# A change to a kernel

A Trainium2 kernel in raw Bass. Each change is traced through the code before it is run; then its result is given, and at the end why.

## The inputs

From the reference program:

~~~python
D_MODEL = 1024
BATCH = 1
SEQ = 256
DEPTH = 2
HEAD_DIM = 64
BRANCH_WIDTH = D_MODEL // 2
MIX_WIDTH = 2 * BRANCH_WIDTH
IN_WIDTH = 4 * MIX_WIDTH
N_HEADS_A = BRANCH_WIDTH // (2 * HEAD_DIM)
N_HEADS_B = BRANCH_WIDTH // HEAD_DIM
N_HEADS_C = BRANCH_WIDTH // HEAD_DIM
N_HEADS_D = BRANCH_WIDTH // HEAD_DIM
DIL_PAIRS = ((128, 1), (512, 4), (2048, 16))
MOBA_BLOCK = 256
MOBA_TOPK = 3
MOBA_CHUNK = 32
Q_BLOCK = 128
N_EVEN = (DEPTH + 1) // 2
N_ODD = DEPTH // 2
EPS = 1e-6
NEG_INF = -1e30
kernel_name = 'hybrid_diff_dilated_moba_stickbreak'
_drawn_inputs = setup_inputs
def setup_inputs(seed: int = 0) -> dict:
    key = jax.random.key(seed)
    ks = jax.random.split(key, 15)
    f32 = jnp.float32
    def nrm(k, shape, sd):
        return jax.random.normal(k, shape, f32) * sd
    return {
        'x': nrm(ks[0], (BATCH, SEQ, D_MODEL), 1.0),
        'c': nrm(ks[1], (BATCH, D_MODEL), 1.0),
        'norm_w': 1.0 + nrm(ks[2], (DEPTH, D_MODEL), 0.02),
        'w_mod': nrm(ks[3], (DEPTH, D_MODEL, 3 * D_MODEL), 0.5 * D_MODEL ** -0.5),
        'b_mod': nrm(ks[4], (DEPTH, 3 * D_MODEL), 0.02),
        'w_in': nrm(ks[5], (DEPTH, D_MODEL, IN_WIDTH), D_MODEL ** -0.5),
        'w_out': nrm(ks[6], (DEPTH, MIX_WIDTH, D_MODEL), MIX_WIDTH ** -0.5),
        'a_q_norm': 1.0 + nrm(ks[7], (N_EVEN, HEAD_DIM), 0.02),
        'a_k_norm': 1.0 + nrm(ks[8], (N_EVEN, HEAD_DIM), 0.02),
        'a_lambda': nrm(ks[9], (N_EVEN, 4, HEAD_DIM), 0.1),
        'a_subln': 1.0 + nrm(ks[10], (N_EVEN, 2 * HEAD_DIM), 0.02),
        'b_q_norm': 1.0 + nrm(ks[11], (N_EVEN, HEAD_DIM), 0.02),
        'b_k_norm': 1.0 + nrm(ks[12], (N_EVEN, HEAD_DIM), 0.02),
        'c_q_norm': 1.0 + nrm(ks[13], (N_ODD, HEAD_DIM), 0.02),
        'c_k_norm': 1.0 + nrm(ks[14], (N_ODD, HEAD_DIM), 0.02),
    }
def setup_inputs(seed=0):
    import zlib
    import numpy as np
    out = dict(_drawn_inputs(seed))
    spreads = {}
    factors = {'norm_w': 8.0,
     'b_mod': 3.503,
     'a_q_norm': 8.0,
     'a_k_norm': 8.0,
     'a_lambda': 8.0,
     'a_subln': 8.0,
     'b_q_norm': 8.0,
     'b_k_norm': 8.0,
     'c_q_norm': 8.0,
     'c_k_norm': 8.0}
    for name, (base, spread) in spreads.items():
        noise = np.random.default_rng([zlib.crc32(name.encode()), seed]).standard_normal(out[name].shape)
        drawn = base * np.exp(spread * noise) if base else spread * noise
        out[name] = __import__('jax').numpy.asarray(drawn.astype(out[name].dtype))
    for name, factor in factors.items():
        out[name] = (out[name] * factor).astype(out[name].dtype)
    return out
~~~

## The kernel

This version passes the check below. Parts that the changes do not touch are left out, as marked.

~~~python
import math
from contextlib import ExitStack
import concourse.bass as bass
from concourse import mybir
F32 = mybir.dt.float32
F32R = mybir.dt.float32r
BF16 = mybir.dt.bfloat16
ALU = mybir.AluOpType
ACT = mybir.ActivationFunctionType
P = 128
D = 1024
S = 256
LAYERS = 2
KB = D // P
HD = 64
EPS = 1e-6
SCALE = HD ** -0.5
MASKED = 1e30
LAMBDA_INIT = 0.8 - 0.6 * math.exp(-0.3 * 0)
CHUNK = 512
UNIT = 256
KH = KB // 2
RAW = 6
PIECES = 3
AHEAD = 2
MAPW = 384
IN_UNITS = 16
UNITS = 20
SLOTS = 2 * UNITS
CHUNKS = UNITS // 2
ORDER = (1, 0, 2, 5, 4, 6, 3, 7)
K1, Q1, V1, K2, Q2, V2, G1, G2 = range(8)
FIRST_MAP = (11, 23)
FIRST_D = 21
TURN_LAG, PV_LAG = 2, 3
TRI_LAG, PV_LAG_D = 2, 3
GATE_AT = (26, 28, 30, 32)
SUBLN_AT = (24, 26)
MOD_AT = {(0, 2 + 3 * g // 2): divmod(g, 4) for g in range(24)}
MOD_AT.update({(1, 4 + 2 * g): divmod(24 + g, 4) for g in range(8)})
MOD_SUM_LAG = 2
MOD_SUM_AT = {(layer, h + MOD_SUM_LAG): i for (layer, h), (i, step) in MOD_AT.items() if step == 3}
MOD_PE = (3, 7)
R_C, R_NORM, R_BMOD = 0, KB, KB + LAYERS * KB
R_QK = R_BMOD + LAYERS * 3 * KB
R_SUBLN = R_QK + 6
ROWS = R_SUBLN + 1
C_ID, C_MEAN, C_HEAD, C_MEAN128, C_TRI, C_NEG = (P * i for i in range(6))
C_DIST, C_CAUSAL, C_DIL = (P * 6 + S * i for i in range(3))
C_LATE = 2 * P
CONSTS = P * 6 + S * 3
V_A, V_B, V_GATE = 0, 2 * KB, 4 * KB
V_QK = 6 * KB
V_SUBLN = V_QK + 6
V_CACT = V_SUBLN + 1
V_TMP = V_CACT + KB
V_LAM = V_TMP + 8
V_EPS = V_LAM + 8
V_N = V_EPS + 2
def work(h):
    if 0 <= h - 2 * IN_UNITS < 4:
        return IN_UNITS + h % 2, (h - 2 * IN_UNITS) // 2
    return h // 2, h % 2
def lo_first(layer, h):
    return h >= 2 * IN_UNITS or h % 2 == 1 and h < 24
def stored_at(h):
    return [h - 36] if 36 <= h < 39 else []
def done(n):
    return SLOTS * (n // UNITS) + next(h for h in range(SLOTS) if work(h) == (n % UNITS, 1)) + 1
def maps_at(layer, h, lag=0):
    out = []
    for m in range(16 if layer == 0 else 8):
        if h == FIRST_MAP[m // 8] + m % 8 + lag - (m == 15 and lag == PV_LAG):
            out.append(m)
    return out
def sticks_at(layer, h, lag=0):
    h -= lag
    return [h - FIRST_D] if layer == 1 and 0 <= h - FIRST_D < 8 else []
def head_of(layer, m):
    if layer == 0 and m < 8:
        return m // 2 if m % 2 else None
    return m - 4 if layer == 0 else 12 + m
def normed(layer, u):
    return u < IN_UNITS and u // 2 in ((K1, Q1, K2, Q2) if layer == 0 else (K1, Q1))
def norms():
    out = []
    for layer in range(LAYERS):
        out.append((layer, -1, "rms", 0))
        for h in range(SLOTS):
            if h % 2 and h >= 3 and normed(layer, (h - 3) // 2):
                out.append((layer, h, "unit", (h - 3) // 2))
            if layer == 0 and h in SUBLN_AT:
                out.append((layer, h, "subln", SUBLN_AT.index(h)))
    return out
NORMS = norms()
def norm_at(layer, h):
    return [(j, kind, i) for j, (la, hh, kind, i) in enumerate(NORMS) if (la, hh) == (layer, h)]
def freed_by_vector(n):
    u = n % UNITS
    return u // 2 in (G1, G2) or u >= IN_UNITS
def frees(n, vector):
    return sum(freed_by_vector(i) == vector for i in range(n + 1))
SQUARED = [sum(kind != "rms" for _, _, kind, _ in NORMS[:j + 1]) for j in range(len(NORMS))]
UNIT_NORMS = [j for j, (_, _, kind, _) in enumerate(NORMS) if kind == "unit"]
def turned_by(layer, m):
    return m // 2 + 1 if layer == 0 and m < 8 else (m - 3 if layer == 0 else 13 + m)
def slope(layer, m):
    if layer == 0 and m < 8:
        return 2.0 ** (-8.0 * (m // 2 + 1) / 4)
    return 2.0 ** (-(m % 8 + 1))
def program(nc, x, w_mod, w_in, w_out, a_lambda, vectors, consts, out):
    with ExitStack() as ctx:
        def sb(name, shape, dt=F32):
            return ctx.enter_context(nc.sbuf_tensor(name, shape, dt))
        def bank(name):
            return ctx.enter_context(nc.psum_tensor(name, [P, 512], F32))
        def sem(name):
            return ctx.enter_context(nc.semaphore(name))
        raw = sb("raw", [P, RAW, KH, CHUNK])
        w_hi = sb("w_hi", [P, PIECES, KH, UNIT], F32R)
        w_lo = sb("w_lo", [P, PIECES, KH, UNIT], F32R)
        h_hi = sb("h_hi", [P, KB, S], F32R)
        h_lo = sb("h_lo", [P, KB, S], F32R)
        y_hi = sb("y_hi", [P, KB, S], F32R)
        y_lo = sb("y_lo", [P, KB, S], F32R)
        xT = sb("xT", [P, KB, S])
        y = sb("y", [P, KB, S])
        gates = sb("gates", [P, KB, S])
        kT = sb("kT", [P, 2, 4, S])
        qZ = sb("qZ", [P, 2, 8, S])
        val = sb("val", [P, 2, 2, CHUNK])
        n_raw = sb("n_raw", [P, 2, 512])
        n_sq = sb("n_sq", [P, 512])
        part_hi = sb("part_hi", [P, 2 * MAPW], F32R)
# ... lines 135 to 159 left out
        out_tok = x_tok
        proj = [bank("proj0"), bank("proj1")]
        sumsq = bank("sumsq")
        score = [bank("score0"), bank("score1"), bank("turned")]
# ... lines 164 to 167 left out
        def bank_of(n):
            u = n % UNITS
            return sumsq if u == IN_UNITS + 1 else proj[u % 2 if u < IN_UNITS + 2 else u - IN_UNITS - 2]
        raw_full = [sem(f"raw_full{i}") for i in range(RAW)]
        w_first = sem("w_first")
        x_in, vec_in, lam_in = sem("x_in"), sem("vec_in"), sem("lam_in")
        cst_in, late_in = sem("cst_in"), sem("late_in")
        masks_ok = sem("masks_ok")
        exact_ok = sem("exact_ok")
        zeroed = sem("zeroed")
        cols_T, cols_ok = sem("cols_T"), sem("cols_ok")
        act_c = sem("act_c")
        vec_c = sem("vec_c")
        xT_T, xT_ok = sem("xT_T"), sem("xT_ok")
        mod_v = sem("mod_v")
        mod_pe = sem("mod_pe")
        mod_part = sem("mod_part")
        pool_step = sem("pool_step")
        mod_T = sem("mod_T")
        scale_ok = sem("scale_ok")
        mod_ok = sem("mod_ok")
        hi_done, lo_done = sem("hi_done"), sem("lo_done")
        half_done = sem("half_done")
        free_act, free_dve = sem("free_act"), sem("free_dve")
        xsq, xsum = sem("xsq"), sem("xsum")
        x_rms, x_normed = sem("x_rms"), sem("x_normed")
        h_pre, h_hi_ok, h_ok = sem("h_pre"), sem("h_hi_ok"), sem("h_ok")
        sq_full, sq_hi_ok, sq_ok = sem("sq_full"), sem("sq_hi_ok"), sem("sq_ok")
        ssq_ok = sem("ssq_ok")
        ln_ok, y0_ok, y0_sq = (sem(n) for n in ("ln_ok", "y0_ok", "y0_sq"))
        nt_ok, norm_ok = sem("nt_ok"), sem("norm_ok")
        g_step, ln_sigmoid = sem("g_step"), sem("ln_sigmoid")
        slope_ok, bias_ok = sem("slope_ok"), sem("bias_ok")
        score_ok, logit_ok, exp_ok, prob_ok = (sem(n) for n in ("score_ok", "logit_ok", "exp_ok", "prob_ok"))
        turn_ok, probsT_ok = sem("turn_ok"), sem("probsT_ok")
        pv_ok, y_raw = sem("pv_ok"), sem("y_raw")
        d_abs, d_exp, d_ln, d_sp = (sem(n) for n in ("d_abs", "d_exp", "d_ln", "d_sp"))
        sp_full_hi, sp_ok, d_tri, d_a = (sem(n) for n in ("sp_full_hi", "sp_ok", "d_tri", "d_a"))
        y_ok, y_hi_ok, y_lo_ok = sem("y_ok"), sem("y_hi_ok"), sem("y_lo_ok")
        out_T, out_ok, stored = sem("out_T"), sem("out_ok"), sem("stored")
        dve_step = sem("dve_step")
        chunks = [("mod_v", i) for i in range(4)] + [("w", 0)]
        needed = {("w", i): 4 * i - AHEAD for i in range(1, CHUNKS * LAYERS)}
        needed.update({("mod_g", i): SLOTS * layer + h for (layer, h), (i, step) in MOD_AT.items() if step == 0})
        chunks += sorted(needed, key=lambda key: (needed[key], key[0] != "w"))
        halves = [(kind, i, half) for kind, i in chunks for half in range(2)]
        place = {key: n for n, key in enumerate(halves)}
        def source(kind, i, half):
            if kind == "mod_v":
                w, col = w_mod[0], CHUNK * ((i + 2) % 4)
            elif kind == "mod_g":
                w, col = (w_mod[0], CHUNK * (4 + i)) if i < 2 else (w_mod[1], CHUNK * (i - 2))
            elif i % CHUNKS < IN_UNITS // 2:
                w, col = w_in[i // CHUNKS], CHUNK * ORDER[i % CHUNKS]
            else:
                w, col = w_out[i // CHUNKS], CHUNK * (i % CHUNKS - IN_UNITS // 2)
            return w[half * KH * P:(half + 1) * KH * P, col:col + CHUNK].rearrange("(k p) n -> p k n", p=P)
        def raw_block(kind, i, k):
            return raw[:, place[kind, i, k // KH] % RAW, k % KH, :]
        def raw_piece(piece):
            u, half = work(piece % SLOTS)
            chunk = CHUNKS * (piece // SLOTS) + u // 2
            return raw[:, place["w", chunk, half] % RAW, :, (u % 2) * UNIT:(u % 2 + 1) * UNIT]
        def wait_raw(eng, kind, i, half):
            n = place[kind, i, half]
            eng.wait_ge(raw_full[n % RAW], 16 * (n // RAW + 1))
        block = ctx.enter_context(nc.Block())
        @block.sync
        def _(sp):
            def load(n):
                if n >= RAW:
# ... lines 239 to 245 left out
                    else:
                        last = max(p for p in range(4) if work(4 * (j % CHUNKS) + p)[1] == half)
                        sp.wait_ge(lo_done, 4 * j + last + 1)
                to, whence = raw[:, n % RAW, :, :], source(*halves[n])
# ... lines 250 to 269 left out
        def _(act):
# ... lines 271 to 275 left out
            for i in range(4):
                act.wait_ge(xT_T, i + 1)
                nc.scalar.activation(xT[:, 2 * i:2 * i + 2, :], proj[i % 2][:, :], ACT.Copy).then_inc(xT_ok, 1)
            def split_hi(piece):
                if piece:
                    wait_raw(act, "w", piece // 4, work(piece % SLOTS)[1])
                else:
                    act.wait_ge(w_first, 16)
                if piece >= PIECES:
                    act.wait_ge(half_done, piece - PIECES + 1)
                nc.scalar.activation(w_hi[:, piece % PIECES, :, :], raw_piece(piece), ACT.Copy).then_inc(hi_done, 1)
            def norm_seed(j, width):
                act.wait_ge(ssq_ok, j + 1)
                if j:
                    act.wait_ge(norm_ok, j)
                nc.scalar.activation(n_y0[:, 0:width], sumsq[:, 0:width], ACT.Ln,
                                     bias=v[:, V_EPS:V_EPS + 1]).then_inc(ln_ok, 1)
                act.wait_ge(ln_ok, j + 1)
                nc.scalar.activation(n_y0[:, 0:width], n_y0[:, 0:width], ACT.Exp, scale=-0.5).then_inc(y0_ok, 1)
                act.wait_ge(y0_ok, j + 1)
                nc.scalar.activation(n_t[:, 0:width], n_y0[:, 0:width], ACT.Square).then_inc(y0_sq, 1)
            def take_unit(layer, u):
                n = UNITS * layer + u
                group, part = u // 2, u % 2
                b = proj[n % 2]
                act.wait_ge(half_done, done(n))
                if normed(layer, u):
                    r = UNIT_NORMS.index(norm_of[layer, u])
                    if r >= 2:
                        act.wait_ge(norm_ok, UNIT_NORMS[r - 2] + 1)
                    nc.scalar.activation(n_raw[:, r % 2, :], b[:, :], ACT.Copy).then_inc(free_act, 1)
                elif group in (V1, V2):
                    nc.scalar.activation(val[:, int(group == V2), :, part * UNIT:(part + 1) * UNIT],
                                         b[:, :].rearrange("p (t n) -> p t n", t=2), ACT.Copy).then_inc(free_act, 1)
                elif group == K2:
                    nc.scalar.activation(kT[:, 1, 2 * part:2 * part + 2, :],
                                         b[:, :].rearrange("p (a s) -> p a s", a=2), ACT.Copy).then_inc(free_act, 1)
                elif group == Q2:
                    act.wait_ge(zeroed, 4)
                    for odd in range(2):
                        half = slice(HD * odd, HD * odd + HD)
                        i = nc.scalar.activation(qZ[half, 1, 4 * part + odd:4 * part + 4:2, :],
                                                 b[half, :].rearrange("p (a s) -> p a s", a=2), ACT.Copy, scale=SCALE)
                    i.then_inc(free_act, 1)
                else:
                    i = 2 * (group - G1) + part
                    act.wait_ge(h_ok, KB * (layer + 1))
                    nc.scalar.activation(gates[:, 2 * i:2 * i + 2, :],
                                         b[:, :].rearrange("p (a s) -> p a s", a=2), ACT.Abs).then_inc(g_step, 1)
                    g, steps = gates[:, 2 * i:2 * i + 2, :], 4 * (4 * layer + i)
                    act.wait_ge(g_step, steps + 1)
                    nc.scalar.activation(g, g, ACT.Exp, scale=-1.0).then_inc(g_step, 1)
                    act.wait_ge(g_step, steps + 2)
                    nc.scalar.activation(g, g, ACT.Ln, bias=1.0).then_inc(g_step, 1)
            def take_gates(layer, i):
                g = gates[:, 2 * i:2 * i + 2, :]
                act.wait_ge(ln_sigmoid, 4 * layer + i + 1)
                nc.scalar.activation(g, g, ACT.Exp).then_inc(g_step, 1)
            def square_x(layer, i):
                if layer:
                    act.wait_ge(free_dve, frees(UNITS * layer - 4 + i, True))
                    act.wait_ge(y_ok, 4 * layer)
                else:
                    act.wait_ge(xT_ok, i + 1)
                nc.scalar.activation(gates[:, 2 * i:2 * i + 2, :], xT[:, 2 * i:2 * i + 2, :], ACT.Square).then_inc(xsq, 1)
            def square_hi(layer, j, kind, i):
                if j > 1:
                    act.wait_ge(ssq_ok, j)
                if kind == "unit":
                    act.wait_ge(free_act, frees(UNITS * layer + i, False))
                    src = n_raw[:, UNIT_NORMS.index(j) % 2, :]
                else:
                    act.wait_ge(y_raw, 2 * i + 2)
                    src = y[:, 2 * i:2 * i + 2, :].rearrange("p a s -> p (a s)")
                nc.scalar.activation(sq_hi, src, ACT.Square).then_inc(sq_hi_ok, 1)
            def store_x(i):
                act.wait_ge(out_T, i + 1)
                act.wait_ge(y_lo_ok, 4 * LAYERS)
                nc.scalar.activation(out_tok[:, :, i * UNIT:(i + 1) * UNIT],
                                     final[i][:, :].rearrange("p (t f) -> p t f", t=2), ACT.Copy).then_inc(out_ok, 1)
            norm_of = {(la, i): j for j, (la, _, kind, i) in enumerate(NORMS) if kind == "unit"}
            for layer in range(LAYERS):
                for i in range(4) if layer == 0 else (3,):
                    square_x(layer, i)
                norm_seed(norm_at(layer, -1)[0][0], S)
                for k in range(KB):
# ... lines 362 to 364 left out
                    act.wait_ge(mod_ok, 1)
                    nc.scalar.activation(h_hi[:, k, :], gates[:, k, :], ACT.Identity,
                                         bias=v[:, V_B + KB * layer + k:V_B + KB * layer + k + 1]).then_inc(h_hi_ok, 1)
                for h in range(SLOTS):
                    if SLOTS * layer + h + AHEAD < SLOTS * LAYERS:
                        split_hi(SLOTS * layer + h + AHEAD)
                    for j, kind, i in norm_at(layer, h + 1):
                        square_hi(layer, j, kind, i)
                    if h % 2 and h < 2 * IN_UNITS:
                        take_unit(layer, h // 2)
                    if h % 2 == 0 and 2 * G1 < h // 2 <= IN_UNITS:
                        take_gates(layer, h // 2 - 1 - 2 * G1)
                    if layer == 0 and h == 1:
                        act.wait_ge(late_in, 16)
                        nc.scalar.activation(exact[:, :, :], cst[:, C_HEAD:C_NEG + P].rearrange("p (a b) -> p a b", a=4),
                                             ACT.Copy).then_inc(exact_ok, 1)
                    for j, _, _ in norm_at(layer, h):
                        norm_seed(j, 512)
                    for m in maps_at(layer, h, TURN_LAG):
                        t = head_of(layer, m)
                        if t is not None:
                            act.wait_ge(turn_ok, t + 1)
                            if t >= 2:
                                act.wait_ge(pv_ok, t - 1)
                            nc.scalar.activation(probsT[:, t % 2, 0:MAPW], turned[:, 0:MAPW], ACT.Copy).then_inc(probsT_ok, 1)
                    for m in maps_at(layer, h, PV_LAG):
                        t = head_of(layer, m)
                        if t is not None and (layer == 0 and m < 8 or m % 2):
                            blk = m // 2
                            act.wait_ge(pv_ok, t + 1)
                            nc.scalar.activation(y[:, blk, :], mixed[:, 0:S], ACT.Copy).then_inc(y_raw, 1)
                    for m in sticks_at(layer, h, TRI_LAG):
                        act.wait_ge(d_tri, m + 1)
                        act.wait_ge(pv_ok, 20 + m - 1)
                        nc.scalar.activation(probsT[:, m % 2, 0:MAPW], score[m % 3][:, 0:MAPW], ACT.Exp).then_inc(d_a, 1)
                    for m in sticks_at(layer, h, PV_LAG_D):
                        if m % 2:
                            act.wait_ge(pv_ok, 20 + m + 1)
                            nc.scalar.activation(y[:, 4 + m // 2, :], mixed[:, 0:S], ACT.Copy).then_inc(y_raw, 1)
                    for m in maps_at(layer, h):
                        M = 16 * layer + m
# ... lines 406 to 425 left out
                    if h in GATE_AT:
                        i = GATE_AT.index(h)
                        act.wait_ge(y_ok, 4 * layer + i + 1)
                        nc.scalar.activation(y_hi[:, 2 * i:2 * i + 2, :], y[:, 2 * i:2 * i + 2, :], ACT.Copy).then_inc(y_hi_ok, 1)
                    if layer == LAYERS - 1:
                        for i in stored_at(h):
# ... lines 432 to 434 left out
        def _(dve):
            steps = [0]
            def link(ins):
                steps[0] += 1
                ins.then_inc(dve_step, 1)
                dve.wait_ge(dve_step, steps[0])
            def col(i, n=1):
                return v[:, i:i + n]
# ... lines 443 to 457 left out
            link(nc.vector.reciprocal(col(V_CACT, KB), col(V_CACT, KB)))
            nc.vector.tensor_tensor(col(V_CACT, KB), col(V_CACT, KB), cols[:, R_C:R_C + KB], ALU.mult).then_inc(vec_c, 1)
            dve.wait_ge(act_c, 2)
            nc.vector.scalar_tensor_tensor(out=col(V_LAM + 4), in0=col(V_LAM + 3), scalar=-LAMBDA_INIT,
# ... lines 462 to 466 left out
            def take_scale(layer, sums):
                b = R_BMOD + 3 * KB * layer
                nw = R_NORM + KB * layer
                link(nc.vector.tensor_tensor(col(V_TMP, KB), sums, cols[:, b + KB:b + 2 * KB], ALU.add))
                link(nc.vector.scalar_tensor_tensor(out=col(V_TMP, KB), in0=col(V_TMP, KB), scalar=1.0,
                                                    in1=cols[:, nw:nw + KB], op0=ALU.add, op1=ALU.mult))
                return nc.vector.tensor_scalar_mul(col(V_A + KB * layer, KB), col(V_TMP, KB), -0.5)
            def take_shift(layer, sums):
                b = R_BMOD + 3 * KB * layer
                return nc.vector.tensor_tensor(col(V_B + KB * layer, KB), sums, cols[:, b:b + KB], ALU.add)
            def take_gate(layer):
                o = 32 * layer + 2 * KB
                b = R_BMOD + 3 * KB * layer + 2 * KB
                return nc.vector.tensor_tensor(col(V_GATE + KB * layer, KB), small[:, o:o + KB],
                                               cols[:, b:b + KB], ALU.add)
            def split_lo(piece):
                dve.wait_ge(hi_done, piece + 1)
                nc.vector.tensor_tensor(w_lo[:, piece % PIECES, :, :], raw_piece(piece),
                                        w_hi[:, piece % PIECES, :, :], ALU.subtract).then_inc(lo_done, 1)
            def refine(j, width, signal=None):
                dve.wait_ge(y0_sq, j + 1)
                nc.vector.scalar_tensor_tensor(out=n_t[:, 0:width], in0=sumsq[:, 0:width], scalar=EPS,
                                               in1=n_t[:, 0:width], op0=ALU.add, op1=ALU.mult).then_inc(nt_ok, 1)
                dve.wait_ge(nt_ok, j + 1)
                i = nc.vector.scalar_tensor_tensor(out=n_t[:, 0:width], in0=n_t[:, 0:width], scalar=-3.0,
                                                   in1=n_y0[:, 0:width], op0=ALU.add, op1=ALU.mult)
                if signal is None:
                    link(i)
                else:
                    i.then_inc(signal, 1)
# ... lines 497 to 525 left out
            def norm_unit(j, layer, u):
                refine(j, 512)
                r = UNIT_NORMS.index(j)
                grp, part = u // 6, u % 2
                is_k = u // 2 in (K1, K2)
                w = V_QK + 4 * layer + 2 * grp + is_k
                if is_k:
                    i = nc.vector.scalar_tensor_tensor(
                        out=kT[:, grp, 2 * part:2 * part + 2, :],
                        in0=n_raw[:, r % 2, :].rearrange("p (a s) -> p a s", a=2), scalar=col(w),
                        in1=n_t[:, :].rearrange("p (a s) -> p a s", a=2), op0=ALU.mult, op1=ALU.mult)
                else:
                    dve.wait_ge(zeroed, 4)
                    for odd in range(2):
                        half = slice(HD * odd, HD * odd + HD)
                        i = nc.vector.scalar_tensor_tensor(
                            out=qZ[half, grp, 4 * part + odd:4 * part + 4:2, :],
                            in0=n_raw[half, r % 2, :].rearrange("p (a s) -> p a s", a=2), scalar=v[half, w:w + 1],
                            in1=n_t[half, :].rearrange("p (a s) -> p a s", a=2), op0=ALU.mult, op1=ALU.mult)
                i.then_inc(norm_ok, 1)
            def norm_subln(j, i):
                refine(j, 512)
                nc.vector.scalar_tensor_tensor(
                    out=y[:, 2 * i:2 * i + 2, :], in0=y[:, 2 * i:2 * i + 2, :], scalar=col(V_SUBLN),
                    in1=n_t[:, :].rearrange("p (a s) -> p a s", a=2), op0=ALU.mult, op1=ALU.mult).then_inc(norm_ok, 1)
            for layer in range(LAYERS):
                if layer:
                    refine(norm_at(layer, -1)[0][0], S)
                for k in range(KB + 1):
                    if layer == 0 and k == KH:
                        split_lo(1)
                    if layer and k < KB:
                        nc.vector.scalar_tensor_tensor(
                            out=gates[:, k, :], in0=xT[:, k, :], scalar=col(V_A + KB * layer + k),
                            in1=n_t[:, 0:S], op0=ALU.mult, op1=ALU.mult).then_inc(h_pre, 1)
                    if k:
                        dve.wait_ge(h_hi_ok, KB * layer + k)
                        nc.vector.scalar_tensor_tensor(
                            out=h_lo[:, k - 1, :], in0=gates[:, k - 1, :], scalar=col(V_B + KB * layer + k - 1),
                            in1=h_hi[:, k - 1, :], op0=ALU.add, op1=ALU.subtract).then_inc(h_ok, 1)
                dve.wait_ge(h_ok, KB * (layer + 1))
                nc.vector.tensor_copy(col(V_TMP), col(V_EPS)).then_inc(norm_ok, 1)
                if layer:
                    nc.vector.tensor_scalar_mul(mask_id[:, :], ident, MASKED)
                    nc.vector.tensor_copy(mask_tri[:, :], tri).then_inc(masks_ok, 1)
                for h in range(SLOTS):
                    u = h // 2
                    n = UNITS * layer + u
                    for j, kind, i in norm_at(layer, h - 1) if h else []:
                        if kind == "unit":
                            norm_unit(j, layer, i)
                        else:
                            norm_subln(j, i)
                    if lo_first(layer, h) and SLOTS * layer + h + AHEAD < SLOTS * LAYERS:
                        split_lo(SLOTS * layer + h + AHEAD)
                    if h % 2 == 0 and 2 * G1 < u <= IN_UNITS:
                        i = u - 1 - 2 * G1
                        g = gates[:, 2 * i:2 * i + 2, :]
                        dve.wait_ge(g_step, 4 * (4 * layer + i) + 4)
                        nc.vector.tensor_tensor(g, proj[(n - 1) % 2][:, :].rearrange("p (a s) -> p a s", a=2), g,
                                                ALU.mult).then_inc(free_dve, 1)
                        dve.wait_ge(free_dve, frees(n - 1, True))
                    if h >= 2 * IN_UNITS and work(h)[1]:
                        i = work(h)[0] - IN_UNITS
                        dve.wait_ge(half_done, SLOTS * layer + h + 1)
                        for fb in range(2):
                            k = 2 * i + fb
                            s = nc.vector.scalar_tensor_tensor(
                                out=xT[:, k, :], in0=bank_of(UNITS * layer + IN_UNITS + i)[:, fb * S:(fb + 1) * S],
                                scalar=col(V_GATE + KB * layer + k), in1=xT[:, k, :], op0=ALU.mult, op1=ALU.add)
                        s.then_inc(free_dve, 1)
                    for m in maps_at(layer, h):
                        M = 16 * layer + m
                        dve.wait_ge(score_ok, M + 1)
                        dve.wait_ge(bias_ok, M + 1)
                        if M >= 2:
                            dve.wait_ge(exp_ok, M - 1)
                        for tile, (cs, bs) in enumerate(((slice(0, P), slice(P, S)), (slice(P, MAPW), slice(0, S)))):
                            i = nc.vector.tensor_tensor_reduce(
                                out=logits[:, M % 2, cs], in0=score[M % 2][:, cs], in1=bias[:, M % 2, bs],
                                scale=1.0, scalar=3e38, op0=ALU.add, op1=ALU.min,
                                accum_out=stat[:, M % 2, tile:tile + 1])
                        i.then_inc(logit_ok, 1)
                    if h in GATE_AT:
                        i = GATE_AT.index(h)
                        ys = y[:, 2 * i:2 * i + 2, :]
                        dve.wait_ge(y_raw, 8 * layer + 2 * i + 2)
                        nc.vector.tensor_tensor(ys, ys, gates[:, 2 * i:2 * i + 2, :], ALU.mult).then_inc(y_ok, 1)
                    if not lo_first(layer, h) and SLOTS * layer + h + AHEAD < SLOTS * LAYERS:
                        split_lo(SLOTS * layer + h + AHEAD)
                    if h % 2 and u < IN_UNITS and u // 2 in (G1, G2):
                        i = u - 2 * G1
                        g = gates[:, 2 * i:2 * i + 2, :]
                        dve.wait_ge(g_step, 4 * (4 * layer + i) + 3)
                        nc.vector.scalar_tensor_tensor(
                            out=g, in0=proj[n % 2][:, :].rearrange("p (a s) -> p a s", a=2), scalar=0.0, in1=g,
                            op0=ALU.min, op1=ALU.subtract).then_inc(ln_sigmoid, 1)
                    if (layer, h) in MOD_AT:
                        i, step = MOD_AT[layer, h]
                        k = KH * (step // 2) + 2 + step % 2
                        w = raw_block("mod_g", i, k)
                        if step % 2 == 0:
                            wait_raw(dve, "mod_g", i, step // 2)
                        if step == 0:
                            if i:
                                dve.wait_ge(pool_step, 9 * i)
                            j = nc.vector.tensor_scalar_mul(acc_v[:, :], w, col(V_CACT + k))
                        else:
                            j = nc.vector.scalar_tensor_tensor(out=acc_v[:, :], in0=w, scalar=col(V_CACT + k),
                                                               in1=acc_v[:, :], op0=ALU.mult, op1=ALU.add)
                        if step % 2 == 0:
                            link(j)
                        else:
                            j.then_inc(mod_part, 1)
                            dve.wait_ge(mod_part, 2 * i + 1 + step // 2)
                    for m in maps_at(layer, h):
                        M = 16 * layer + m
                        dve.wait_ge(exp_ok, M + 1)
                        st = stat[:, M % 2, :]
                        link(nc.vector.reciprocal(st[:, 4:6], st[:, 2:4]))
                        for tile, cs in enumerate((slice(0, P), slice(P, MAPW))):
                            if layer == 0 and m < 8 and m % 2:
                                if tile == 0:
                                    link(nc.vector.tensor_scalar_mul(st[:, 6:8], st[:, 4:6], col(V_LAM + 4)))
                                i = nc.vector.scalar_tensor_tensor(
                                    out=probs[:, M % 3, cs], in0=probs[:, M % 3, cs], scalar=st[:, 6 + tile:7 + tile],
                                    in1=probs[:, (M - 1) % 3, cs], op0=ALU.mult, op1=ALU.add)
                            else:
                                i = nc.vector.tensor_scalar_mul(probs[:, M % 3, cs], probs[:, M % 3, cs],
# ... lines 655 to 657 left out
                    for m in sticks_at(layer, h):
# ... lines 659 to 663 left out
                        nc.vector.scalar_tensor_tensor(
                            out=probs[:, m % 3, 0:MAPW], in0=score[m % 3][:, 0:MAPW], scalar=0.0,
                            in1=logits[:, m % 2, 0:MAPW], op0=ALU.max, op1=ALU.add).then_inc(d_sp, 1)
                    if h in GATE_AT:
                        i = GATE_AT.index(h)
                        dve.wait_ge(y_hi_ok, 4 * layer + i + 1)
                        nc.vector.tensor_tensor(y_lo[:, 2 * i:2 * i + 2, :], y[:, 2 * i:2 * i + 2, :],
# ... lines 671 to 681 left out
        def _(pool):
# ... lines 683 to 686 left out
            def square(layer, h):
                for j, kind, i in norm_at(layer, h):
                    if kind == "unit":
                        pool.wait_ge(free_act, frees(UNITS * layer + i, False))
                        src = n_raw[:, UNIT_NORMS.index(j) % 2, :]
                    else:
                        pool.wait_ge(y_raw, 2 * i + 2)
                        src = y[:, 2 * i:2 * i + 2, :].rearrange("p a s -> p (a s)")
                    nc.gpsimd.tensor_tensor(n_sq[:, :], src, src, ALU.mult).then_inc(sq_full, 1)
                    pool.wait_ge(sq_full, SQUARED[j])
                    pool.wait_ge(sq_hi_ok, SQUARED[j])
                    nc.gpsimd.tensor_tensor(sq_lo, n_sq[:, :], sq_hi, ALU.subtract).then_inc(sq_ok, 1)
                    pool.wait_ge(sq_ok, SQUARED[j])
            def split_softplus(m):
                pool.wait_ge(d_sp, m + 1)
                if m >= 2:
                    pool.wait_ge(d_tri, m - 1)
                else:
                    pool.wait_ge(ssq_ok, len(NORMS))
                sp = probs[:, m % 3, 0:MAPW]
                nc.gpsimd.tensor_copy(sp_hi[m % 2], sp).then_inc(sp_full_hi, 1)
                pool.wait_ge(sp_full_hi, m + 1)
                nc.gpsimd.tensor_tensor(sp_lo[m % 2], sp, sp_hi[m % 2], ALU.subtract).then_inc(sp_ok, 1)
            def make_bias(layer, m):
                M = 16 * layer + m
                if M >= 2:
                    pool.wait_ge(logit_ok, M - 1)
                mask = dilated if layer == 0 and m >= 8 else causal
                nc.gpsimd.tensor_scalar(bias[:, M % 2, :], dist, slope(layer, m), 0.0, ALU.mult, ALU.add).then_inc(slope_ok, 1)
                pool.wait_ge(slope_ok, M + 1)
                nc.gpsimd.tensor_tensor(bias[:, M % 2, :], bias[:, M % 2, :], mask, ALU.add).then_inc(bias_ok, 1)
# ... lines 718 to 720 left out
            for k in range(KB):
                nc.gpsimd.tensor_tensor(gates[:, k, :], xT[:, k, :], n_t[:, 0:S], ALU.mult).then_inc(x_normed, 1)
            pool.wait_ge(scale_ok, 1)
            for k in range(KB):
                pool.wait_ge(x_normed, k + 1)
                nc.gpsimd.tensor_scalar(gates[:, k, :], gates[:, k, :], v[:, V_A + k:V_A + k + 1], 0.0,
                                        ALU.mult, ALU.add).then_inc(h_pre, 1)
            pool.wait_ge(late_in, 16)
            for layer in range(LAYERS):
                for h in range(SLOTS):
# ... lines 731 to 733 left out
                    if (layer, h) in MOD_AT:
# ... lines 735 to 741 left out
                        if step == 0:
                            pool.wait_ge(mod_T, 3 + i)
                            nc.gpsimd.tensor_scalar(acc, w, scalar, 0.0, ALU.mult, ALU.add).then_inc(pool_step, 2)
                            pool.wait_ge(pool_step, 9 * i + 2)
                        else:
                            nc.gpsimd.tensor_scalar(w, w, scalar, 0.0, ALU.mult, ALU.add).then_inc(pool_step, 1)
                            pool.wait_ge(pool_step, 9 * i + 2 * step + 1)
                            nc.gpsimd.tensor_tensor(acc, acc, w, ALU.add).then_inc(pool_step, 1)
# ... lines 750 to 755 left out
                if layer < LAYERS - 1:
                    pool.wait_ge(mod_T, 5 + 4)
                    for k in range(1, KB - 2):
                        pool.wait_ge(xsq, 4 * (layer + 1) + k // 2 + 1)
                        so_far = gates[:, 0, :] if k == 1 else x_sum
                        nc.gpsimd.tensor_tensor(x_sum, so_far, gates[:, k, :], ALU.add).then_inc(xsum, 1)
                        pool.wait_ge(xsum, k)
                    pool.wait_ge(ssq_ok, norm_at(layer + 1, -1)[0][0] + 1)
        @block.tensor
        def _(pe):
            def mm(o, a, b, start, stop):
                return nc.tensor.matmul(o, a, b, start=start, stop=stop, skip_group_check=True)
            def mm3(o, a_hi, a_lo, b_hi, b_lo, start, stop):
                mm(o, a_hi, b_hi, start, False)
                mm(o, a_hi, b_lo, False, False)
                return mm(o, a_lo, b_hi, False, stop)
            def mod_columns(acc, sums, start=True):
                for f in range(4):
                    s = mm(sums[:, f:f + 1], acc[:, f * P:(f + 1) * P], v[:, V_EPS + 1:V_EPS + 2], start, True)
                s.then_inc(mod_T, 1)
            def x_mean_squares(layer):
                if layer:
                    pe.wait_ge(nt_ok, norm_at(layer, -1)[0][0])
                    pe.wait_ge(free_dve, frees(UNITS * layer - 3, True))
                    pe.wait_ge(xsum, KB - 3)
                    mm(sumsq[:, 0:S], mean, x_sum, True, False)
                for k in range(KB - 2 if layer else 0, KB):
                    if k % 2 == 0:
                        pe.wait_ge(xsq, 4 * layer + k // 2 + 1)
                    s = mm(sumsq[:, 0:S], mean, gates[:, k, :], k == 0, k == KB - 1)
                s.then_inc(ssq_ok, 1)
# ... lines 787 to 815 left out
            def mean_squares(j, kind):
                pe.wait_ge(exact_ok, 1)
                if j:
                    pe.wait_ge(nt_ok, j)
                pe.wait_ge(sq_ok, SQUARED[j])
                ones = head_mean_r if kind == "unit" else mean128_r
                mm(sumsq[:, :], ones, sq_hi, True, False)
                mm(sumsq[:, :], ones, sq_lo, False, True).then_inc(ssq_ok, 1)
            def turn(layer, m, t):
                M = 16 * layer + m
                pe.wait_ge(prob_ok, M + 1)
                if t:
                    pe.wait_ge(probsT_ok, t)
                for b in range(3):
                    s = nc.tensor.transpose(turned[:, b * P:(b + 1) * P], probs[:, M % 3, b * P:(b + 1) * P], ident)
                s.then_inc(turn_ok, 1)
            def mix(layer, m, t):
                grp, wide = m // 8, layer == 0 and m < 8
                hh = m % 8
                if wide:
                    o, f = mixed[:, :], slice(P * (hh // 2), P * (hh // 2) + P)
                else:
                    o, f = mixed[HD * (hh % 2):HD * (hh % 2) + HD, :], slice(HD * hh, HD * hh + HD)
                if wide or m % 2 == 0:
                    pe.wait_ge(y_raw, 8 * layer + m // 2)
                mm(o[:, 0:S], val[:, grp, 0, f], probsT[:, t % 2, 0:S], True, False)
                mm(o[:, P:S], val[:, grp, 1, f], probsT[:, t % 2, S:MAPW], False, True).then_inc(pv_ok, 1)
            def scores(layer, m):
                M = 16 * layer + m
                grp, hh = m // 8, m % 8
                if m % 8 == 0:
                    pe.wait_ge(norm_ok, max(j for j in UNIT_NORMS if NORMS[j][0] == layer and NORMS[j][3] // 6 == grp) + 1)
                if M >= 2:
                    pe.wait_ge(logit_ok, M - 1)
                q, k = qZ[:, grp, hh, :], kT[:, grp, hh // 2, :]
                mm(score[M % 2][:, 0:P], q[:, 0:P], k[:, 0:P], True, True)
                mm(score[M % 2][:, P:MAPW], q[:, P:S], k[:, 0:S], True, True).then_inc(score_ok, 1)
            def stick_logits(m):
                if m == 0:
                    pe.wait_ge(free_act, frees(UNITS + 2 * Q2 + 1, False))
                    pe.wait_ge(masks_ok, 1)
                    pe.wait_ge(logit_ok, 24)
# ... lines 858 to 863 left out
                mm(score[m % 3][:, 0:P], mask_id[:, :], mask_tri[:, :], False, False)
                mm(score[m % 3][:, S:MAPW], mask_id[:, :], mask_tri[:, :], False, False).then_inc(score_ok, 1)
            def stick_sums(m):
                pe.wait_ge(sp_ok, m + 1)
                for part in (sp_hi[m % 2], sp_lo[m % 2]):
                    mm(score[m % 3][:, 0:MAPW], tri_r, part, False, False)
                    s = mm(score[m % 3][:, P:S], neg_r, part[:, S:MAPW], False, part is sp_lo[m % 2])
                s.then_inc(d_tri, 1)
            def project(layer, h):
# ... lines 873 to 877 left out
                if half == 0 and u == IN_UNITS + 1:
                    pe.wait_ge(nt_ok, sum(la <= layer for la, _, _, _ in NORMS))
                elif half == 0 and n >= 2:
                    was = IN_UNITS - 1 + UNITS * layer if u == IN_UNITS + 3 else n - 2
                    if freed_by_vector(was):
                        pe.wait_ge(free_dve, frees(was, True))
                    else:
                        pe.wait_ge(free_act, frees(was, False))
                parts = ((0, 1), (2, 3)) if u in (0, IN_UNITS, IN_UNITS + 1) else ((0, 1, 2, 3),)
                for kks in parts:
# ... lines 888 to 904 left out
            def attend(layer, h):
# ... lines 906 to 911 left out
                for m in maps_at(layer, h, PV_LAG):
                    t = head_of(layer, m)
                    if t is not None:
                        pe.wait_ge(probsT_ok, t + 1)
                        if m % 8 == (1 if layer == 0 and m < 8 else 0):
                            pe.wait_ge(free_act, frees(UNITS * layer + 2 * (V1 if m < 8 else V2) + 1, False))
                        mix(layer, m, t)
                for m in sticks_at(layer, h, TRI_LAG):
                    stick_sums(m)
                for m in sticks_at(layer, h, PV_LAG_D):
                    pe.wait_ge(d_a, m + 1)
                    if m == 0:
                        pe.wait_ge(free_act, frees(UNITS + 2 * V2 + 1, False))
                    mix(1, 8 + m, 20 + m)
                for m in maps_at(layer, h):
# ... lines 927 to 935 left out
            def turn_x(i):
                pe.wait_ge(free_dve, frees(UNITS * LAYERS - 4 + i, True))
                for t in range(2):
                    for f in range(2):
                        s = nc.tensor.transpose(final[i][:, (2 * t + f) * P:(2 * t + f + 1) * P],
                                                xT[:, 2 * i + f, t * P:(t + 1) * P], ident)
                s.then_inc(out_T, 1)
# ... lines 943 to 956 left out
def constants():
    import numpy as np
    p, col = np.arange(P)[:, None], np.arange(S)[None, :]
    d = P + p - col
    count = sum(((d % dil == 0) & (d <= window)).astype(int) for window, dil in ((128, 1), (512, 4), (2048, 16)))
    inside = (d >= 0) & (count > 0)
    f = np.arange(P)[None, :]
    parts = [p == f, np.full((P, P), 1.0 / D), (p // HD == f // HD) / HD, np.full((P, P), 1.0 / P),
             -1.0 * (p >= f), np.full((P, P), -1.0),
             d, np.where(d >= 0, 0.0, MASKED), np.where(inside, -np.log(np.maximum(count, 1)), MASKED)]
    return np.concatenate([np.asarray(a, np.float32) for a in parts], axis=1)
def small_vectors(inputs):
    import numpy as np
    rows = [np.reshape(inputs[name], (-1, P)) for name in ("c", "norm_w", "b_mod")]
    rows += [np.concatenate([inputs[f"{g}_{qk}_norm"]] * 2, axis=1) for g in "abc" for qk in "qk"]
    rows += [inputs["a_subln"]]
    used = np.concatenate(rows, axis=0)
    return np.concatenate([used, np.zeros((P - len(used), P), used.dtype)], axis=0)
def kernel(**inputs):
# ... lines 976 to 982 left out
    args = [nc.dram_tensor(name, a.shape, mybir.dt.from_np(a.dtype), kind="ExternalInput").ap()
            for name, a in arrays.items()]
    out = nc.dram_tensor("out_x", (1, S, D), F32, kind="ExternalOutput").ap()
# ... lines 986 to 988 left out
~~~

## The check

Each version is built for the chip and then run in the instruction-level simulator with its race detector on. The run must end, and the outputs must be finite and agree with the reference within bounds. A version can fail by a data race, a semaphore race, a deadlock, NaN or inf, wrong values, a read of memory that it has not written, or a refusal by the build. The simulator fills memory that was never written with NaN and refuses most reads of bytes that still belong to an earlier tile. The race detector takes semaphore waits and drains, with what follows from them, as order. Queue order serves between TensorE's matmuls and transposes, except in the row-tile case below; on another engine it does not order a compute instruction's write after an earlier compute instruction's read, whatever the distance. It also counts as data races, when nothing orders them, two engines on one PSUM bank and 32-partition quadrant, reads included; two matmuls from different row tiles of one tiling mode into one bank and quadrant; and two Pool instructions in which different Q7 cores both read or both write the same 16 partitions, the cores being counted from each operand's start partition. A wait on an engine's compute instruction covers its earlier compute instructions. Most reads of SBUF or PSUM bytes last written under another tensor's name are refused, padding included.

## Change 1, to the kernel above

~~~diff
--- before.py
+++ after.py
@@ -34,7 +34,7 @@
 FIRST_D = 21
 TURN_LAG, PV_LAG = 2, 3
 TRI_LAG, PV_LAG_D = 2, 3
-GATE_AT = (26, 28, 30, 32)
+GATE_AT = (28, 29, 30, 32)
 SUBLN_AT = (24, 26)
 MOD_AT = {(0, 2 + 3 * g // 2): divmod(g, 4) for g in range(24)}
 MOD_AT.update({(1, 4 + 2 * g): divmod(24 + g, 4) for g in range(8)})
@@ -96,8 +96,7 @@
 def norm_at(layer, h):
     return [(j, kind, i) for j, (la, hh, kind, i) in enumerate(NORMS) if (la, hh) == (layer, h)]
 def freed_by_vector(n):
-    u = n % UNITS
-    return u // 2 in (G1, G2) or u >= IN_UNITS
+    return n % UNITS >= IN_UNITS
 def frees(n, vector):
     return sum(freed_by_vector(i) == vector for i in range(n + 1))
 SQUARED = [sum(kind != "rms" for _, _, kind, _ in NORMS[:j + 1]) for j in range(len(NORMS))]
@@ -196,7 +195,8 @@
         ssq_ok = sem("ssq_ok")
         ln_ok, y0_ok, y0_sq = (sem(n) for n in ("ln_ok", "y0_ok", "y0_sq"))
         nt_ok, norm_ok = sem("nt_ok"), sem("norm_ok")
-        g_step, ln_sigmoid = sem("g_step"), sem("ln_sigmoid")
+        g_step = sem("g_step")
+        ln_sigmoid, silu_ok = sem("ln_sigmoid"), sem("silu_ok")
         slope_ok, bias_ok = sem("slope_ok"), sem("bias_ok")
         score_ok, logit_ok, exp_ok, prob_ok = (sem(n) for n in ("score_ok", "logit_ok", "exp_ok", "prob_ok"))
         turn_ok, probsT_ok = sem("turn_ok"), sem("probsT_ok")
@@ -303,6 +303,8 @@
                     r = UNIT_NORMS.index(norm_of[layer, u])
                     if r >= 2:
                         act.wait_ge(norm_ok, UNIT_NORMS[r - 2] + 1)
+                    if layer:
+                        act.wait_ge(silu_ok, 4 * layer)
                     nc.scalar.activation(n_raw[:, r % 2, :], b[:, :], ACT.Copy).then_inc(free_act, 1)
                 elif group in (V1, V2):
                     nc.scalar.activation(val[:, int(group == V2), :, part * UNIT:(part + 1) * UNIT],
@@ -320,8 +322,13 @@
                 else:
                     i = 2 * (group - G1) + part
                     act.wait_ge(h_ok, KB * (layer + 1))
+                    if i < 2:
+                        act.wait_ge(norm_ok, max(j for j in UNIT_NORMS if NORMS[j][0] == layer) + 1)
+                    else:
+                        act.wait_ge(silu_ok, 4 * layer + i - 1)
                     nc.scalar.activation(gates[:, 2 * i:2 * i + 2, :],
                                          b[:, :].rearrange("p (a s) -> p a s", a=2), ACT.Abs).then_inc(g_step, 1)
+                    nc.scalar.activation(n_raw[:, i % 2, :], b[:, :], ACT.Copy).then_inc(free_act, 1)
                     g, steps = gates[:, 2 * i:2 * i + 2, :], 4 * (4 * layer + i)
                     act.wait_ge(g_step, steps + 1)
                     nc.scalar.activation(g, g, ACT.Exp, scale=-1.0).then_inc(g_step, 1)
@@ -578,13 +585,6 @@
                             norm_subln(j, i)
                     if lo_first(layer, h) and SLOTS * layer + h + AHEAD < SLOTS * LAYERS:
                         split_lo(SLOTS * layer + h + AHEAD)
-                    if h % 2 == 0 and 2 * G1 < u <= IN_UNITS:
-                        i = u - 1 - 2 * G1
-                        g = gates[:, 2 * i:2 * i + 2, :]
-                        dve.wait_ge(g_step, 4 * (4 * layer + i) + 4)
-                        nc.vector.tensor_tensor(g, proj[(n - 1) % 2][:, :].rearrange("p (a s) -> p a s", a=2), g,
-                                                ALU.mult).then_inc(free_dve, 1)
-                        dve.wait_ge(free_dve, frees(n - 1, True))
                     if h >= 2 * IN_UNITS and work(h)[1]:
                         i = work(h)[0] - IN_UNITS
                         dve.wait_ge(half_done, SLOTS * layer + h + 1)
@@ -610,15 +610,23 @@
                         i = GATE_AT.index(h)
                         ys = y[:, 2 * i:2 * i + 2, :]
                         dve.wait_ge(y_raw, 8 * layer + 2 * i + 2)
+                        dve.wait_ge(silu_ok, 4 * layer + i + 1)
                         nc.vector.tensor_tensor(ys, ys, gates[:, 2 * i:2 * i + 2, :], ALU.mult).then_inc(y_ok, 1)
+                    if h % 2 == 0 and 2 * G1 < u <= IN_UNITS:
+                        i = u - 1 - 2 * G1
+                        g = gates[:, 2 * i:2 * i + 2, :]
+                        dve.wait_ge(g_step, 4 * (4 * layer + i) + 4)
+                        nc.vector.tensor_tensor(g, n_raw[:, i % 2, :].rearrange("p (a s) -> p a s", a=2), g,
+                                                ALU.mult).then_inc(silu_ok, 1)
                     if not lo_first(layer, h) and SLOTS * layer + h + AHEAD < SLOTS * LAYERS:
                         split_lo(SLOTS * layer + h + AHEAD)
                     if h % 2 and u < IN_UNITS and u // 2 in (G1, G2):
                         i = u - 2 * G1
                         g = gates[:, 2 * i:2 * i + 2, :]
                         dve.wait_ge(g_step, 4 * (4 * layer + i) + 3)
+                        dve.wait_ge(free_act, frees(n, False))
                         nc.vector.scalar_tensor_tensor(
-                            out=g, in0=proj[n % 2][:, :].rearrange("p (a s) -> p a s", a=2), scalar=0.0, in1=g,
+                            out=g, in0=n_raw[:, i % 2, :].rearrange("p (a s) -> p a s", a=2), scalar=0.0, in1=g,
                             op0=ALU.min, op1=ALU.subtract).then_inc(ln_sigmoid, 1)
                     if (layer, h) in MOD_AT:
                         i, step = MOD_AT[layer, h]
~~~

### Trace

1. The diff, hunk by hunk.
 - `GATE_AT` goes from (26, 28, 30, 32) to (28, 29, 30, 32). It places the y gating on Vector and the y_hi and y_lo work.
 - `freed_by_vector` now holds only for units 16 to 19, which alters every `frees` count on `free_act` and `free_dve`.
 - New semaphore `silu_ok`.
 - `take_unit`, normed branch: in layer 1 a wait `silu_ok >= 4` before writing `n_raw`.
 - `take_unit`, gate branch: a wait on `norm_ok` (i < 2) or `silu_ok` (i >= 2), and a Copy of the proj bank into `n_raw[:, i % 2, :]` with `free_act`.
 - Vector: the early silu block, with its `free_dve` increment and its `free_dve` self-wait, is removed.
 - Vector: a `silu_ok` wait is added in the gate block, and a silu block reading `n_raw` is placed after it.
 - Vector: the ln-sigmoid operation gains a `free_act` wait and reads `n_raw` instead of PSUM.

2. Timetable. G1 = 6, so gate units are u = 12..15 with i = 0..3. `take_unit` and the ln-sigmoid operation run at h = 25, 27, 29, 31. `take_gates` and the silu run when `h % 2 == 0 and 2 * G1 < u <= IN_UNITS`, that is h = 26, 28, 30, 32, with `i = u - 1 - 2 * G1` = 0, 1, 2, 3.

3. Do the `free_act` counts still match? Every input unit gives one increment: normed 1, V 1, layer-1 K2 1, layer-1 Q2 1 (the second of the two), gate 1 now. `frees(12, False)` is 13, and unit 12's Copy makes the thirteenth. For layer 1, `frees(32, False)` is 16 + 13 = 29, again equal. `free_dve` now gets only the four output-unit increments per layer: `frees(17, True)` = 2, from units 16 and 17, which is what `frees(UNITS * layer - 3, True)` asks. The counts agree.

4. Can PE overwrite a proj bank too early? For n = 14, `was` = 12 and PE waits `free_act >= 13`. That increment sits on the Copy, after the Abs on the same engine, and a wait on an engine's compute instruction covers its earlier compute instructions. For u = 19, `was` = 15 and `free_act >= 16`. Vector no longer reads the gate units' banks, so nothing else has to be waited for.

5. Who last used `n_raw` before the gate Copy at h = 25, layer 0? NORMS of layer 0 are rms (0), units (1..8, at h = 3, 5, 7, 9, 15, 17, 19, 21), then subln (9, 10). The wait is `norm_ok >= 9`. Norms 7 and 8 used both slots; norm 8 runs on Vector at h = 22. Pool and ScalarE also read the slots for squares, but norm 8 waits `y0_sq`, which follows `ssq_ok`, which follows `sq_ok`, which Pool gives after `sq_hi_ok`. All readers are therefore ordered before the overwrite. This wait closes both slots for i = 0 and 1.

6. Slot reuse for i = 2 (h = 29): ScalarE waits `silu_ok >= 1`, so silu 0, and the ln-sigmoid operation before it on Vector, have read slot 0. Silu 0 is at Vector h = 26. For i = 3 it waits `silu_ok >= 2`, from silu 1 at h = 28. Both are reachable.

7. Data into the ln-sigmoid operation at h = 25: `g_step >= 3` covers Abs, Exp and Ln on `gates`, and `free_act >= 13` covers the Copy into `n_raw`. The operands are SBUF on Vector, fp32 and `[P, 2, S]` after rearrange, as shape and engine require. Since the Copy precedes Exp and Ln on ScalarE, the second wait costs nothing. Legal and ordered.

8. The removed block took away `dve.wait_ge(free_dve, frees(n - 1, True))`, which ordered the silu before the gate multiply. Its replacement is `dve.wait_ge(silu_ok, 4 * layer + i + 1)` in the gate block. Does the increment it needs always precede it on the Vector queue? In one trip of h the printed order is now: gate block, then silu block.
 - h = 26: not in `GATE_AT`; silu 0 runs, `silu_ok` = 1.
 - h = 28: gate index 0 waits `silu_ok >= 1`, met. Then silu 1, `silu_ok` = 2.
 - h = 29: gate index 1 waits `silu_ok >= 2`, met. No silu at odd h.
 - h = 30: gate index 2 waits `y_raw >= 6`, then `silu_ok >= 3`. The value is 2. The third increment belongs to silu 2, with u = 15 and i = 2, placed after this wait in the same trip on the same engine.

9. Could any other instruction raise `silu_ok`? It is a new name, and its only `then_inc` in the diff is in the silu block on Vector. The left-out lines are unchanged and so cannot name it. The wait can never be met: Vector stops at h = 30 of layer 0, waiting for an instruction behind it on its own queue. The move to h = 29 gave gates 0 and 1 a later place than their silu, while gates 2 and 3 keep h = 30 and 32, the very trips of silu 2 and 3. At h = 32 the same would hold: `silu_ok >= 4` with only 3 given.

10. What stops with it? ScalarE at h = 30 passes `take_gates` for i = 2, since ln-sigmoid 2 came at Vector h = 29, and then blocks on `y_ok >= 3`. The later `lo_done` and `free_dve` increments never come. No engine can release Vector.

11. Does something fail before that? Gate 0 at h = 28 reads y after norm_subln 0 (Vector h = 25) and `y_raw >= 2`; gate 1 at h = 29 after norm_subln 1 (h = 27). ScalarE's y_hi steps at 28 and 29 wait `y_ok` 1 and 2, which Vector gives in those trips, and y_lo waits `y_hi_ok` after them. `silu_ok` has one incrementing engine with rising values, so no semaphore race appears. The layer-1 wait `silu_ok >= 4` is never reached. The left-out parts of `attend` and `stick_logits` do not bear on the blocked wait.

12. Weighing. The new accesses of `n_raw` and the reworked counts hold where printed. The one fault is the order of wait and increment on Vector at h = 30, certain on every schedule because both sit in one queue. The forecast is a deadlock in layer 0, with Vector waiting for `silu_ok` 3 while it stands at 2.

Verdict before the run: it deadlocks (chance of passing: 2 in 100).

### Result

The version deadlocked.

~~~text
DeadlockException: Deadlock detected!
simulate(): machine quiescent with 11 timeline(s) still parked — deadlock:
  Core 0: DVE waits for an instruction of its own.
  Core 0: DVE is stuck at I-1659 (TensorTensor, kernel.py:614): silu_ok (Sem151) is 2 and must be >= 3. DVE I-1661 (TensorTensor, kernel.py:619) would add 1, but comes 1 instruction after this wait, on the same engine; 5 more instructions would add to it.
  Core 0: SP is stuck at I-148 (EventSemaphore, just before kernel.py:254): pool_step (Sem124) is 44 and must be >= 45. PL I-2304 (TensorTensor, kernel.py:761) would add 1, but PL is stuck at it; 24 more instructions would add to it.
  Core 0: PL is stuck at I-2304 (TensorTensor, kernel.py:761): mod_part (Sem123) is 9 and must be >= 10. DVE I-1664 (TensorScalarPtr, kernel.py:642) would add 1, but comes 3 instructions after I-1659, where DVE is stuck; 6 more instructions would add to it.
  Core 0: PE is stuck at I-3606 (EventSemaphore, just before kernel.py:775): lo_done (Sem129) is 32 and must be >= 33. DVE I-1663 (TensorTens
~~~

## Trying a fix

Step 8 found it: Vector's gate block waits for `silu_ok` 3 at 2, while I-1661, the silu block, stands behind it. Steps 9 and 10 foretell h = 32 and the stopped engines. Putting silu first cures both trips and keeps `GATE_AT`; the message is cut at PE.

~~~diff
--- before.py
+++ after.py
@@ -607,4 +607,10 @@
                                 accum_out=stat[:, M % 2, tile:tile + 1])
                         i.then_inc(logit_ok, 1)
+                    if h % 2 == 0 and 2 * G1 < u <= IN_UNITS:
+                        i = u - 1 - 2 * G1
+                        g = gates[:, 2 * i:2 * i + 2, :]
+                        dve.wait_ge(g_step, 4 * (4 * layer + i) + 4)
+                        nc.vector.tensor_tensor(g, n_raw[:, i % 2, :].rearrange("p (a s) -> p a s", a=2), g,
+                                                ALU.mult).then_inc(silu_ok, 1)
                     if h in GATE_AT:
                         i = GATE_AT.index(h)
@@ -613,10 +619,4 @@
                         dve.wait_ge(silu_ok, 4 * layer + i + 1)
                         nc.vector.tensor_tensor(ys, ys, gates[:, 2 * i:2 * i + 2, :], ALU.mult).then_inc(y_ok, 1)
-                    if h % 2 == 0 and 2 * G1 < u <= IN_UNITS:
-                        i = u - 1 - 2 * G1
-                        g = gates[:, 2 * i:2 * i + 2, :]
-                        dve.wait_ge(g_step, 4 * (4 * layer + i) + 4)
-                        nc.vector.tensor_tensor(g, n_raw[:, i % 2, :].rearrange("p (a s) -> p a s", a=2), g,
-                                                ALU.mult).then_inc(silu_ok, 1)
                     if not lo_first(layer, h) and SLOTS * layer + h + AHEAD < SLOTS * LAYERS:
                         split_lo(SLOTS * layer + h + AHEAD)
~~~

At h = 30 and 32 the silu now raises `silu_ok` to 3 and 4 before the gate waits for it, in both layers. The silu itself waits for `take_gates`, which ScalarE issues earlier in the same trip than its `y_ok` wait, so no new cycle appears. Layer 1's reuse of `n_raw` runs for the first time; its `silu_ok` and `norm_ok` waits cover the printed readers. The remaining risk is a left-out line that reads `n_raw` or counts on the old release. Chance of passing: 90 in 100.

The patched version passed the check.

The run confirms that silu before gate clears h = 30 and 32 and that no printed or left-out reader of `n_raw` races; the patched version was not run on a chip. The forecast's 3 and 4 "in both layers" are layer 0's counts; layer 1's are 7 and 8. The patch cures the fault, but gate 0 at h = 28 now follows silu 1, which it does not need. Moving the last two `GATE_AT` entries to 31 and 33 would also put each gate after its silu; that version was not run.

## Why change 1 failed

The deciding rule comes from the code: a wait on Vector cannot be met by an increment that stands behind it on Vector's own queue. In the passing kernel gates 2 and 3 also sat at 30 and 32, but the silu block came first in the trip and `dve.wait_ge(free_dve, frees(n - 1, True))` closed it.

On a chip. It would hang too: the Trainium skill, in its PSUM page, makes VectorE's queue strict FIFO, and its page on hangs lists unsatisfiable semaphore waits.

The trace in hindsight. The forecast of a deadlock was right, by the right cause. Step 8 decided it, and the patched version, which only swaps the two blocks, bears it out.

Step 9 has one false wording: "The move to h = 29 gave gates 0 and 1 a later place". Only gate 1 moved to 29, from 28; gate 0 moved from 26 to 28. Its conclusion stands.

Step 1 says too much with "alters every `frees` count": in layer 0 the counts for units below 12 are unchanged, for example `frees(5, False)` is 6 before and after. The counts that step 3 checks are right.

Step 10's claim that ScalarE "then blocks on `y_ok >= 3`" passes over left-out ScalarE lines at h = 30, and the printed message does not reach ScalarE. The same step's stopped `lo_done` is confirmed.

The second instance that step 9 named, gate 3 at h = 32, was not reached by the failing run. The patched version puts silu 3 before it in that trip and so lacks it.

To carry over. When a wait and an increment that it needs sit on one in-order engine queue, list both by loop trip and by place within the trip, and check every index, since the first ones can be met while a later one falls in the same trip ahead of its increment.
